# A change to a kernel

A Trainium2 kernel in raw Bass. Each change is traced through the code before it is run; then its result is given, and at the end why.

## The inputs

From the reference program:

~~~python
D_MODEL = 1024
BATCH = 1
SEQ = 256
DEPTH = 1
N_MEM = 256
EPS = 1e-6
FOX_HEADS = 8
FOX_HEAD_DIM = 64
FOX_WIDTH = FOX_HEADS * FOX_HEAD_DIM
Q_BLOCK = 128
GDN_HEADS = 4
GDN_HEAD_DIM = 128
GDN_WIDTH = GDN_HEADS * GDN_HEAD_DIM
CONV_WIDTH = 4
CHUNK = 64
MIX_WIDTH = FOX_WIDTH + GDN_WIDTH
IN_PROJ_SIZES = (FOX_WIDTH, FOX_WIDTH, FOX_WIDTH, FOX_HEADS,
                 GDN_WIDTH, GDN_WIDTH, GDN_WIDTH, GDN_WIDTH, GDN_HEADS, GDN_HEADS)
IN_PROJ_WIDTH = sum(IN_PROJ_SIZES)
SPLIT_POINTS = tuple(np.cumsum(IN_PROJ_SIZES)[:-1].tolist())
MEM_HEADS = 4
MEM_HEAD_DIM = D_MODEL // MEM_HEADS
D_FF = 2816
FFN_RESIDUAL_WEIGHT = 0.5
CONV_WIDTH_2 = D_MODEL
CONV_TAPS = 31
DIFF_HEADS = 8
DIFF_HEAD_DIM = 64
DIFF_V_DIM = 2 * DIFF_HEAD_DIM
QK_WIDTH = DIFF_HEADS * 2 * DIFF_HEAD_DIM
ATTN_WIDTH = DIFF_HEADS * DIFF_V_DIM
ROPE_THETA = 500000.0
ROPE_DIM = DIFF_HEAD_DIM // 4
IN_SIZES = (CONV_WIDTH_2, CONV_WIDTH_2, QK_WIDTH, QK_WIDTH, ATTN_WIDTH, D_MODEL, D_MODEL)
def setup_inputs(seed=0):
    out = dict(first_inputs(seed))
    for name, value in second_inputs(seed + 1).items():
        if name != "x":
            out[name + "_2"] = value
    return out
def setup_inputs(seed=0):
    import zlib
    import numpy as np
    out = dict(_drawn_inputs(seed))
    spreads = {}
    factors = {'ffn1_post_norm': 3.338,
     'gdn_out_norm': 3.304,
     'mix_post_norm': 2.901,
     'mem_pre_norm': 3.858,
     'mem_kv_norm': 2.733,
     'mem_post_norm': 3.343,
     'ffn2_pre_norm': 4.346,
     'ffn2_post_norm': 6.842,
     'norm1_g_2': 6.874,
     'conv_dw_b_2': 64.0,
     'conv_ln_g_2': 43.695,
     'conv_ln_b_2': 64.0,
     'b_pw2_2': 64.0,
     'q_norm_g_2': 8.0,
     'k_norm_g_2': 8.0,
     'lambda_q1_2': 64.0,
     'lambda_k1_2': 64.0,
     'lambda_q2_2': 8.0,
     'lambda_k2_2': 8.0,
     'subln_g_2': 39.775,
     'norm2_g_2': 6.784,
     'router_bias_2': 8.0}
    for name, (base, spread) in spreads.items():
        noise = np.random.default_rng([zlib.crc32(name.encode()), seed]).standard_normal(out[name].shape)
        drawn = base * np.exp(spread * noise) if base else spread * noise
        out[name] = __import__('jax').numpy.asarray(drawn.astype(out[name].dtype))
    for name, factor in factors.items():
        out[name] = (out[name] * factor).astype(out[name].dtype)
    return out
~~~

## The kernel

This version passes the check below. Parts that the changes do not touch are left out, as marked.

~~~python
from contextlib import ExitStack
import math
import numpy as np
import concourse.bass as bass
from concourse import mybir
F32 = mybir.dt.float32
F32R = mybir.dt.float32r
I32 = mybir.dt.int32
ALU = mybir.AluOpType
ACT = mybir.ActivationFunctionType
AX = mybir.AxisListType
P = 128
D = 1024
DC = D // P
S = 256
T = S // P
# ... lines 17 to 20 left out
N_EXP = 64
NS = 4
SLOT = DC * 512 + 2 * D
# ... lines 24 to 29 left out
class Steps:
    def __init__(self, eng, own):
        self.eng, self.own, self.count = eng, own, {}
    def __call__(self, ins, sem=None):
        sem = self.own if sem is None else sem
        self.count[sem.name] = self.count.get(sem.name, 0) + 1
        ins.then_inc(sem, 1)
        self.eng.wait_ge(sem, self.count[sem.name])
class Queue:
    def __init__(self, eng, full, free):
        self.eng, self.full, self.free, self.n = eng, full, free, 0
    def fill(self):
        if self.n >= 8:
            self.eng.wait_ge(self.free, self.n - 7)
        self.n += 1
        return (self.n - 1) % 8
    def take(self):
        self.n += 1
        self.eng.wait_ge(self.full, self.n)
        return (self.n - 1) % 8
    def emptied(self):
        if self.n:
            self.eng.wait_ge(self.free, self.n)
class Banks:
    def __init__(self, eng, full, free, banks):
        self.eng, self.full, self.free, self.banks, self.n = eng, full, free, banks, 0
    def fill(self):
        if self.n >= len(self.banks):
            self.eng.wait_ge(self.free, self.n - len(self.banks) + 1)
        self.n += 1
        return self.banks[(self.n - 1) % len(self.banks)]
    def take(self):
        self.n += 1
        self.eng.wait_ge(self.full, self.n)
        return self.banks[(self.n - 1) % len(self.banks)]
    def emptied(self):
        self.eng.wait_ge(self.free, self.n)
# ... lines 67 to 79 left out
def program(nc, A, out, ctx):
    sems = {}
    def sem(name):
        if name not in sems:
            sems[name] = ctx.enter_context(nc.semaphore(name))
        return sems[name]
    def sb(name, shape, dt=F32):
        return ctx.enter_context(nc.sbuf_tensor(name, shape, dt))
    ring = [sb(f"ring{i}", [P, SLOT]) for i in range(NS)]
    wide = [r[:, 0:DC * 512].rearrange("p (c n) -> p c n", c=DC) for r in ring]
    down = [r[:, DC * 512:SLOT].rearrange("p (f n) -> p f n", f=2) for r in ring]
    h = sb("h", [P, T, D])
    xn = sb("xn", [P, T, D])
    xT = sb("xT", [P, DC, S])
    ident = sb("ident", [P, P])
    tri1 = sb("tri1", [P, 2 * P])
    tri, ones = tri1[:, 0:P], tri1[:, P:2 * P]
# ... lines 97 to 101 left out
    earlier = sb("earlier", [P, 8, 8])
    eps = sb("eps", [P, 1])
    eps4 = sb("eps4", [P, 1])
    stat = sb("stat", [P, 32])
    sm = sb("sm", [P, 528])
# ... lines 107 to 109 left out
    ps = [ctx.enter_context(nc.psum_tensor(f"bank{i}", [P, 512], F32)) for i in range(8)]
    hybrid_gates = nc.dram_tensor("hybrid_gates", [2, P, T, D], F32).ap()
    def view(t, start, shape):
        v = t[:, start:start + int(np.prod(shape))]
        names = "abcd"[:len(shape)]
        if len(shape) > 1:
            v = v.rearrange(f"p ({' '.join(names)}) -> p {' '.join(names)}",
                            **{k: s for k, s in zip(names, shape)})
        return v
# ... lines 119 to 122 left out
    def every(ap, *shape):
        for _ in shape:
            ap = ap.unsqueeze(1)
        return ap.to_broadcast([ap.shape[0], *shape, ap.shape[-1]])
    def along(ap, n):
        ap = ap.unsqueeze(len(ap.shape))
        return ap.to_broadcast([*ap.shape[:-1], n])
    psum_full, psum_free = sem("psum_full"), sem("psum_free")
# ... lines 131 to 144 left out
    class Pe:
# ... lines 146 to 155 left out
        def get(self):
            self.sets += 1
            self.eng.wait_ge(operands_set, self.sets)
        def leave_out(self, n):
            self.q.n += n
            self.eng.sem_inc(psum_full, n)
        def released(self):
            release.append((psum_full, self.q.n))
    class Vec:
# ... lines 165 to 170 left out
        def ask(self):
            self.eng.sem_inc(scalar_in, 1)
        def answer(self):
            self.outs += 1
            self.eng.wait_ge(scalar_out, self.outs)
        def hand(self):
            b = self.q.take()
            handed.append((b, self.q.n))
            return b
        def pass_on(self, n):
            for _ in range(n):
                self.q.n += 1
                passed.append(((self.q.n - 1) % 8, self.q.n))
            self.do.count[psum_free.name] = self.do.count.get(psum_free.name, 0) + n
        def taken_back(self):
            self.eng.wait_ge(psum_free, self.do.count[psum_free.name])
        def give_back(self, n):
            self.eng.sem_inc(psum_free, n)
            self.do.count[psum_free.name] = self.do.count.get(psum_free.name, 0) + n
# ... lines 190 to 197 left out
    class Act:
# ... lines 199 to 203 left out
        def get(self):
            self.ins += 1
            self.eng.wait_ge(scalar_in, self.ins)
        def put(self):
            self.eng.sem_inc(scalar_out, 1)
        def take(self):
            b, full = passed[self.own]
            self.own += 1
            self.eng.wait_ge(psum_full, full)
            return b
        def taken(self):
            self.eng.wait_ge(psum_free, passed[self.own - 1][1])
# ... lines 216 to 218 left out
        def hand(self):
            self.hands += 1
            return handed[self.hands - 1]
        def full(self, hand):
            self.eng.wait_ge(psum_full, hand[1])
            return ps[hand[0]]
# ... lines 225 to 287 left out
    def vec_to_features_shared(v, dst, chunks, gain=None, shift=None):
        for c in range(0, chunks, 2):
# ... lines 290 to 295 left out
            else:
                for k in range(2):
                    one = slice(c + k, c + k + 1)
                    more = (None, ALU.mult) if shift is None else \
# ... lines 300 to 302 left out
            ins.then_inc(psum_free, 1)
            v.do.count[psum_free.name] += 1
        v.taken_back()
    def act_to_features(a, dst, chunks, gain=None, shift=None):
        for c in range(2, chunks, 4):
            b = a.take()
            if gain is None:
                a.eng.activation(dst[:, c:c + 2, :], view(ps[b], 0, (2, S)), ACT.Copy)\
                 .then_inc(psum_free, 1)
            else:
                for k in range(2):
                    one = slice(c + k, c + k + 1)
                    how, more = (ACT.Copy, {}) if shift is None else \
# ... lines 316 to 318 left out
                ins.then_inc(psum_free, 1)
    def pe_tiles_to_features(pe, src, chunks):
        banks = [pe.q.fill() for _ in range(0, chunks, 2)]
        full = pe.q.n
        for t in range(T):
            pe.get()
            for c in range(chunks):
# ... lines 326 to 330 left out
                if t == T - 1 and c % 2:
                    ins.then_inc(psum_full, 1)
        pe.mods_before = None
    def pe_to_features(pe, src, chunks):
        for c in range(0, chunks, 2):
# ... lines 336 to 340 left out
            ins.then_inc(psum_full, 1)
# ... lines 342 to 344 left out
    def pe_tokens(pe, lhs, n=512, bias=None):
        w = wide[pe.slot()]
        for t in range(T):
# ... lines 348 to 353 left out
            ins.then_inc(psum_full, 1)
        pe.released()
    def pe_features(pe, rhs):
        w = wide[pe.slot()]
        for f in range(0, 4, 2):
# ... lines 359 to 364 left out
            ins.then_inc(psum_full, 1)
# ... lines 366 to 382 left out
    class Sp:
        def __init__(self, eng):
            self.eng, self.block = eng, 0
        def load(self, parts):
# ... lines 387 to 390 left out
            pairs = parts(b % NS)
# ... lines 392 to 430 left out
        for k, hand in enumerate(got):
# ... lines 432 to 449 left out
    def pe_ff(pe, tag, n):
# ... lines 451 to 468 left out
        for a, j in rounds(pe.eng, n, PEEL):
# ... lines 470 to 472 left out
            for f in range(2):
                pe.eng.wait_ge(low_set[f], b + 1)
                bank = ps[4 + 2 * (a % 2) + f]
                for k in range(2):
                    for c in range(DC):
                        if a == f == k == c % 2 == 0:
                            pe.get()
                        for i, (w, x) in enumerate(PAIRS):
                            ins = pe.eng.matmul(bank[:, k * S:(k + 1) * S],
# ... lines 482 to 484 left out
                                                skip_group_check=True)
# ... lines 486 to 498 left out
    def vec_cut_first(v, tag, base, p):
        high_set, low_set = ff_weight_sems(tag)
        v.eng.wait_ge(high_set[p], 1)
        v.eng.tensor_tensor(ff_w[p][1][:], raw_piece(base % NS, p), ff_w[p][0][:].bitcast(F32),
                            ALU.subtract).then_inc(low_set[p], 1)
    def act_ff(ac, tag, n, base):
        gu_full, silu_set, hidden_set, down_done = ff_sems(tag)
        high_set, _ = ff_weight_sems(tag)
        def cut(a, j, p):
            s = (base + a) % NS
            high = last_down[0] if p == 2 and a == n - 1 else ff_w[p][0]
            ac.eng.activation(high[:], raw_piece(s, p), ACT.Copy).then_inc(high_set[p], 1)
        def arrived(a, j):
            ac.eng.wait_ge(loaded[(base + a) % NS], 16 * LOADS * ((base + a) // NS + 1 + j))
        for a, j in rounds(ac.eng, n, PEEL):
            b = a + NS * j
            more = a + 1 < n
# ... lines 516 to 530 left out
    def vec_ff(v, tag, n, base):
# ... lines 532 to 534 left out
        def cut(a, j, p):
            v.eng.wait_ge(high_set[p], a + NS * j + 1)
            high, low = last_down if p == 2 and a == n - 1 else ff_w[p]
            v.eng.tensor_tensor(low[:], raw_piece((base + a) % NS, p),
                                high[:].bitcast(F32), ALU.subtract).then_inc(low_set[p], 1)
# ... lines 540 to 641 left out
    def pe_mod_parts(pe, full, fill):
        for n in range(2):
# ... lines 644 to 650 left out
            ins.then_inc(full, 1)
# ... lines 652 to 709 left out
    def mixer():
# ... lines 711 to 806 left out
        def pe_part(pe):
# ... lines 808 to 854 left out
            def scores(t):
# ... lines 856 to 1068 left out
            def product(half):
                for n in range(2):
                    for t in range(T):
                        for c in range(4 * half, 4 * half + 4):
                            ins = mm(ps[banks[2 * n + t]][:], xT[:, c, t * P:(t + 1) * P],
                                     w[n][:, c, :], start=c == 0, stop=c == DC - 1,
                                     skip_group_check=True)
                        if half:
                            ins.then_inc(psum_full, 1)
# ... lines 1078 to 1091 left out
        def vec_part(v):
            e, do, wait = v.eng, v.do, v.eng.wait_ge
            tt, ts, cp = e.tensor_tensor, e.tensor_scalar, e.tensor_copy
# ... lines 1095 to 1212 left out
            for t in range(T):
                kw = (t + 1) * P
                for heads in bank_heads(t, FH):
                    b = mine.take()
                    of = slice(heads[0], heads[-1] + 1, 2)
# ... lines 1218 to 1381 left out
    def memory():
# ... lines 1383 to 1393 left out
        def mem_rows():
            flat = ring[mem_block[0] % NS][:]
# ... lines 1396 to 1398 left out
        def pe_transposes(pe, to):
            left = list(range(0, DC, 2))
            def bank():
# ... lines 1402 to 1412 left out
                ins.then_inc(to.full, 1)
# ... lines 1414 to 1448 left out
        def pe_part(pe):
# ... lines 1450 to 1458 left out
            def last_values(t):
# ... lines 1460 to 1463 left out
                ins.then_inc(psum_full, 1)
# ... lines 1465 to 1473 left out
            for t in range(T):
                for hd in range(0, MH, 2):
# ... lines 1476 to 1481 left out
                    ins.then_inc(psum_full, 1)
# ... lines 1483 to 1487 left out
            for t in range(T):
                pe.get()
                for hd in range(0, MH, 2):
# ... lines 1491 to 1496 left out
                    ins.then_inc(psum_full, 1)
# ... lines 1498 to 1500 left out
            for c in range(0, DC, 2):
# ... lines 1502 to 1507 left out
                ins.then_inc(psum_full, 1)
# ... lines 1509 to 1514 left out
            def take(dst, n):
                for c in range(0, DC, 2):
                    b = v.q.take()
                    do(e.tensor_copy(dst[:, c:c + 2, :], view(ps[b], 0, (2, S))), psum_free)
# ... lines 1519 to 1603 left out
    def hybrid():
# ... lines 1605 to 1673 left out
        def pe_part(pe):
# ... lines 1675 to 1682 left out
            def features(to):
                w = wide[pe.slot()]
                for f in range(0, 4, 2):
# ... lines 1686 to 1691 left out
                    ins.then_inc(to.full, 1)
                release.append((to.full, to.n))
            def tokens(to, w, lhs, t, bias=None):
# ... lines 1695 to 1700 left out
                ins.then_inc(to.full, 1)
# ... lines 1702 to 1714 left out
            def to_features(to, src):
                for c in range(0, DC, 2):
# ... lines 1717 to 1721 left out
                    ins.then_inc(to.full, 1)
            def scores(t):
# ... lines 1724 to 1753 left out
            def y_features(t):
                wait(y_set, t + 1)
                src = y_attn[:, t].rearrange("p (q c) -> p c q", c=DC)
                for c0, to in ((0, to_vec), (4, to_act)):
# ... lines 1758 to 1760 left out
                    ins.then_inc(to.full, 1)
# ... lines 1762 to 1824 left out
        def vec_part(v):
            e, do = v.eng, v.do
            tt, ts, cp, stt = e.tensor_tensor, e.tensor_scalar, e.tensor_copy, \
# ... lines 1828 to 1842 left out
            left = 2 * math.pi
# ... lines 1844 to 1901 left out
            for i in range(2 * T):
# ... lines 1903 to 1911 left out
                do(tt(x1, x1, rot_b[:, i], ALU.subtract))
                do(tt(x2, x2, rot_a[:, i], ALU.add))
            e.sem_inc(qk_ready, 1)
            v.answer()
# ... lines 1916 to 1920 left out
            for c in range(0, HEADS, 2):
                b = mine.take()
                do(cp(qT[:, c:c + 2, :], view(ps[b], 0, (2, S))), vec_free)
            e.sem_inc(qT_set, 1)
            wait(gate_stored, 32)
            for t in range(T):
                for maps in bank_heads(t, MAPS):
# ... lines 1928 to 1930 left out
                    if t:
                        do(cp(dst[:, :, 0:P], got[:, :, 0:P]))
                    do(tt(dst[:, :, t * P:], got[:, :, t * P:], every(causal[:], len(maps)),
                          ALU.add), vec_free)
            for t in range(T):
                do(e.tensor_reduce(mx[:, t], tiles[t], AX.X, ALU.max))
                do(ts(mx[:, t], mx[:, t], -HD ** -0.5, None, ALU.mult))
                v.ask()
            def weigh(t):
# ... lines 1940 to 1942 left out
                do(tt(tiles[t], tiles[t], along(den[:, t], kw), ALU.mult))
                do(tt(tiles[t][:, 0::2, :], tiles[t][:, 0::2, :], tiles[t][:, 1::2, :], ALU.add))
                e.sem_inc(soft_set, 1)
            def keys(t):
                for i in range(0, HEADS * (t + 1), 4):
                    b = mine.take()
                    do(cp(softT[:, i:i + 4, :], view(ps[b], 0, (4, P))), vec_free)
                e.sem_inc(softT_set, 1)
            heads = [y_attn[:, t].rearrange("p (h d) -> p h d", h=HEADS) for t in range(T)]
            def attended(t):
                for c in range(0, D, 512):
                    b = mine.take()
                    do(cp(y_attn[:, t, c:c + 512], ps[b][:]), vec_free)
# ... lines 1956 to 1958 left out
                v.ask()
            def sub_norm(t):
                v.answer()
                do(e.reciprocal(oss[:, t], oss[:, t]))
                do(ts(oss[:, t], oss[:, t], 1.0 - LAMBDA0, None, ALU.mult))
                do(tt(heads[t], heads[t], along(oss[:, t], P), ALU.mult))
                do(tt(heads[t], heads[t], every(sub_g, HEADS), ALU.mult))
# ... lines 1966 to 1974 left out
            def y_features(t):
                b = mine.take()
                do(cp(xT[:, 0:4, t * P:(t + 1) * P], view(ps[b], 0, (4, P))), vec_free)
                e.sem_inc(y_vec, 1)
            for t in range(T):
                v.answer()
                weigh(t)
            keys(0)
            v.ask()
# ... lines 1984 to 1997 left out
            def product(t):
# ... lines 1999 to 2005 left out
                v.ask()
# ... lines 2007 to 2011 left out
        def act_part(a):
            f, do = a.eng.activation, a.do
            act_norm(a, h)
            act_to_features(a, xT, DC, modT[:, 0], modT[:, 1])
            a.get()
            do(f(lam[:, 0:2], lam[:, 0:2], ACT.Exp))
            do(f(trig, ang, ACT.Sin))
            a.put()
            wait = a.eng.wait_ge
            mine = Banks(a.eng, act_full, act_free, ACT_BANKS)
            def evict(dst, src, how=ACT.Copy, **more):
                do(f(dst, src, how, **more), act_free)
            for c in range(0, DC, 2):
                b = mine.take()
                do(f(acc[:, c:c + 2, :], view(ps[b], 0, (2, S)), ACT.Sigmoid), sig_set)
                a.eng.sem_inc(act_free, 1)
                do.count[act_free.name] = do.count.get(act_free.name, 0) + 1
# ... lines 2029 to 2044 left out
            def gates(dst, n):
                for t in range(T):
                    b = mine.take()
                    evict(dst[:, t, n * 512:(n + 1) * 512], ps[b][:], ACT.Sigmoid)
            conv_tokens(0)
            value_columns(0)
            a.get()
            do(f(ss, ss, ACT.Sqrt, bias=eps[:], scale=1.0 / HD))
            a.put()
            value_columns(1)
            conv_tokens(1)
            a.get()
# ... lines 2057 to 2059 left out
            do(f(var, var, ACT.Sqrt, bias=eps[:], scale=1.0 / D))
            a.put()
# ... lines 2062 to 2081 left out
            def exps(t):
                a.get()
# ... lines 2084 to 2086 left out
                a.put()
# ... lines 2088 to 2092 left out
            a.get()
            wait(gate_stored, 32)
            a.eng.dma_start(gate_conv, hybrid_gates[0]).then_inc(gate_back, 16)
            a.get()
            do(f(oss[:, 0], oss[:, 0], ACT.Sqrt, bias=eps[:], scale=1.0 / P))
            a.put()
            a.get()
            do(f(oss[:, 1], oss[:, 1], ACT.Sqrt, bias=eps[:], scale=1.0 / P))
            a.put()
            for t in range(T):
                b = mine.take()
                evict(xT[:, 4:8, t * P:(t + 1) * P], view(ps[b], 0, (4, P)))
# ... lines 2105 to 2118 left out
    def experts():
        GROUPS, PER, TOP_GROUPS, SCALE = 8, 8, 4, 2.5
        SEATS, LANES, STEPS = 32, 4, 32
        COLS = LANES * STEPS
        NOCT = STEPS // 2
# ... lines 2124 to 2141 left out
        turn, e = carve(e, T, COLS)
        turn64, e = carve(e, T, N_EXP)
        seat, e = carve(e, T, COLS, 2)
        count1, e = carve(e, P)
        token1, e = carve(e, S)
        own, e = carve(e, 2, 2)
        sh_sg, e = carve(e, 2, S)
        sh_hid, e = carve(e, 2, S)
        router, e = carve(e, DC, N_EXP)
        gate2 = gainb[1][:]
        s2, b2 = modT[:, 2], modT[:, 3]
        gates, e = carve(e, T, N_EXP)
        scores, e = carve(e, T, N_EXP)
        choice, e = carve(e, T, N_EXP)
        left, e = carve(e, T, N_EXP)
        best, e = carve(e, T, GROUPS, 8)
        more, e = carve(e, T, GROUPS, GROUPS)
        bias64, e = carve(e, N_EXP)
        parts_F, e = carve(e, 2, 512)
        assert e <= BIAS0
        ties, x = carve(tables0, N_EXP)
        order, x = carve(x, N_EXP)
        number, x = carve(x, N_EXP + 2)
# ... lines 2165 to 2172 left out
        gsum, rank, total = view(sm, 0, (T, GROUPS)), view(sm, 16, (T, GROUPS)), \
            view(sm, 32, (T,))
        upto, since, share, start = view(sm, 40, (4,)), view(sm, 44, (1,)), view(sm, 45, (2,)), \
            view(sm, 47, (2, 2))
        rows = view(sm, 64, (2 * COLS,))
        FIELD = 64
        expert_at = sb("step_experts", [1, STEPS], I32)
        fresh = sb("step_new_lanes", [1, STEPS], I32)
        word = sb("step_word", [1, STEPS])
        packed = [x[:].rearrange("p a b -> p (a b)").rearrange("p (c n) -> p c n", c=DC)
                  for x in (xn, xT)]
        router_loaded = sem("router_loaded")
        tokens_high_set, tokens_low_set = sem("tokens_high_set"), sem("tokens_low_set")
        shared_full, shared_silu = sem("shared_gu_full"), sem("shared_silu_set")
        shared_hid, shared_done = sem("shared_hidden_set"), sem("shared_down_done")
        gate2_parts_set = sem("gate2_parts_set")
        mask_set, counts_full, rank_full = sem("expert_mask_set"), sem("counts_full"), \
            sem("expert_rank_full")
# ... lines 2191 to 2196 stand in the diff
        own_full, own_set, seated_set = sem("own_full"), sem("own_set"), sem("seated_set")
        gu_full = sem("step_gu_full")
        silu_set, hid_set = sem("step_silu_set"), sem("step_hid_set")
        hidT_full, hidT_set = sem("step_hidT_full"), sem("step_hidT_set")
        y_full, y_high_set, y_low_set = sem("step_y_full"), sem("y_high_set"), sem("y_low_set")
        routed_done = sem("routed_done")
# ... lines 2203 to 2209 left out
        def pool_part(eng, g, load_bias):
# ... lines 2211 to 2217 left out
            eng.dma_start(router, weight("w_router_2").rearrange("(p c) n -> p c n", c=DC))\
               .then_inc(router_loaded, 16)
            eng.dma_start(bias64, A["router_bias_2"][0].partition_broadcast(P))\
               .then_inc(router_loaded, 16)
        def pe_part(pe):
            mm, tr, wait = pe.eng.matmul, pe.eng.transpose, pe.eng.wait_ge
            for _ in pe_mod_parts(pe, psum_full, pe.q.fill):
                pe.released()
# ... lines 2226 to 2249 stand in the diff
                for c in range(DC):
                    at = slice((2 * k + f) * P, (2 * k + f + 1) * P)
                    ins = mm(ps[4 + f][:, k * S:(k + 1) * S], wide[s][:, c, at], xT[:, c, :],
# ... lines 2253 to 2264 stand in the diff
                for n in range(2):
                    c = 2 * k + n
                    for t in range(T):
                        for x, part in enumerate((tok_high, tok_low)):
                            ins = mm(bank[:, n * 256:(n + 1) * 256], part[:, t, c, :],
                                     picks[q % 2][:, t].rearrange("p m s -> p (m s)"),
                                     start=t == 0 and x == 0, stop=t == T - 1 and x == 1)
                ins.then_inc(pick_full, 1)
            def owners(i):
                for t in range(T):
                    for g in range(LANES):
                        ins = mm(ps[4 + i % 2][SEATS * g:SEATS * (g + 1), 256:258],
                                 picks[i // 2 % 2][:, t, LANES * (i % 2) + g, :].bitcast(F32),
                                 seat[:, t, LANES * i + g, :], start=t == 0, stop=t == T - 1)
                ins.then_inc(own_full, 1)
            def scatter(i, t):
                wait(y_low_set, 2 * (i + 1))
                wait(seated_set, i + 1)
                for n in range(2):
                    for part in (y_high, y_low):
                        mm(ps[2 * t + n][:], seated[i % 2][:, t * P:(t + 1) * P], part[:, n, :],
# ... lines 2286 to 2291 stand in the diff
            for t in range(T):
# ... lines 2293 to 2301 stand in the diff
               stop=True).then_inc(order_full, 1)
# ... lines 2303 to 2318 stand in the diff
                at = slice(t * P, (t + 1) * P)
                mm(ps[6][:, at], turnT[few, at], now, start=True, stop=False)
                mm(ps[6][:, at], ones[few], shift, start=False, stop=True)
# ... lines 2322 to 2331 stand in the diff
            wait(picks_set, 1)
            owners(0)
            for k in range(4):
                if k >= 2:
                    wait(packed_set, k - 1)
                pick(0, k)
            lanes = [slot_of(g) for g in range(LANES)]
            for i in range(STEPS):
                q, half = i // 2, i % 2
                more = q + 1 < NOCT
                wait(packed_set, 4 * (q + 1))
                wait(own_set, i + 1)
                for part in range(4):
                    wait(gu_in[part], 16 * LANES * (i + 1))
                    for c in range(PIECE_C * part, PIECE_C * (part + 1)):
                        for g, s in enumerate(lanes):
                            at = half * P + g * SEATS
                            ins = mm(ps[4 + half][SEATS * g:SEATS * (g + 1), :],
                                     packed[q % 2][:, c, at:at + SEATS], wide[s][:, c, :],
                                     start=c == 0, stop=c == DC - 1, skip_group_check=True)
# ... lines 2352 to 2354 left out
                if more:
# ... lines 2356 to 2362 left out
                if more:
# ... lines 2364 to 2370 left out
                for n in range(2):
                    if more:
                        wait(packed_set, 4 * (q + 1) + 2 * half + n + 1)
                    for j in range(2):
                        for g, s in enumerate(lanes):
                            r = slice(SEATS * g, SEATS * (g + 1))
                            ins = mm(ps[6 + n][r, :], hidT[:, j, r],
                                     down[s][:, j, n * 512:(n + 1) * 512],
                                     start=j == 0, stop=j == 1, skip_group_check=True)
                    ins.then_inc(y_full, 1)
            wait(seated_set, STEPS)
            for n in range(2):
                wait(y_low_set, 2 * STEPS - 1 + n)
                for t in range(T):
                    for part in (y_high, y_low):
                        ins = mm(ps[2 * t + n][:],
                                 seated[(STEPS - 1) % 2][:, t * P:(t + 1) * P], part[:, n, :],
                                 start=False, stop=part is y_low, skip_group_check=True)
                    if n or t:
                        ins.then_inc(routed_done, 1)
        def vec_part(v):
            e, do, wait = v.eng, v.do, v.eng.wait_ge
            tt, ts, cp = e.tensor_tensor, e.tensor_scalar, e.tensor_copy
            v.pass_on(2)
            vec_norm_tile(v, h, 1)
            v.feed()
            v.ask()
            vec_to_features_shared(v, xT, DC, s2, b2)
            v.feed()
# ... lines 2400 to 2436 stand in the diff
            do(ts(number[few], ps[7][few, 128:194], 1.0 / SEATS, 0.5 - 0.5 / SEATS, ALU.mult,
                  ALU.add))
            do(ts(number[few], number[few], ROUND, None, ALU.add))
            do(ts(number[few], number[few], -ROUND, None, ALU.add))
            do(e.scalar_tensor_tensor(ties[few], number[few, 0:N_EXP], of, tri[few, few],
                                      ALU.is_equal, ALU.mult))
# ... lines 2443 to 2465 stand in the diff
            do(tt(gates, scores, left, ALU.mult))
            do(e.tensor_reduce(total, gates, AX.X, ALU.add))
            do(e.reciprocal(total, total))
            do(ts(total, total, SCALE, None, ALU.mult))
            do(tt(gates, gates, along(total, N_EXP), ALU.mult), gates_set)
            wait(experts_full, 1)
            do(cp(rows[0:1], ps[7][0:1, 256:512]))
            first, second = rows[0:1, 0:COLS], rows[0:1, COLS:2 * COLS]
# ... lines 2474 to 2480 left out
            do(tt(second, first, second, ALU.subtract))
            do(ts(first, first, -1.0, 0.0, ALU.add, ALU.max))
            pack_lanes(expert_at, first, float(FIELD))
            do(ts(second, second, 0.0, None, ALU.not_equal))
            pack_lanes(fresh, second, 2.0)
            do(tt(again[few], block[few, 0], block[few, 1], ALU.is_equal))
            do(ts(offset[few], block[few, 0], since[few], -float(SEATS), ALU.subtract, ALU.mult))
            do(e.scalar_tensor_tensor(offset[few], again[few], -4.0 * S, offset[few],
                                      ALU.mult, ALU.add))
            do(tt(offset[few], offset[few], blocks[few, 0], ALU.mult))
# ... lines 2491 to 2496 stand in the diff
                    do(tt(picks[q % 2][:, t], every(count1[:, 0:SEATS], 2 * LANES),
                          along(turn[:, t, at], SEATS), ALU.is_equal),
                       picks_set if t == T - 1 else None)
            def seats(i):
                wait(own_full, i + 1)
                do(cp(own[:, i % 2], ps[4 + i % 2][:, 256:258]), own_set)
                do(ts(seated[i % 2][:], token1, own[:, i % 2, 0:1], None, ALU.is_equal),
                   seated_set)
            wait(seats_full, 1)
# ... lines 2506 to 2514 stand in the diff
                half = i % 2
                wait(silu_set, i + 1)
                do(e.scalar_tensor_tensor(hid, ps[4 + half][:, 256:512], own[:, half, 1:2], sg,
                                          ALU.mult, ALU.mult), hid_set)
                wait(hidT_full, i + 1)
                do(cp(hidT, view(ps[4 + half], 0, (2, P))), hidT_set)
# ... lines 2521 to 2524 left out
                for n in range(2):
                    wait(y_high_set, 2 * i + n + 1)
                    do(tt(y_low[:, n, :], ps[6 + n][:], y_high[:, n, :].bitcast(F32),
                          ALU.subtract), y_low_set)
            vec_gated_product(v, ff_bank, gate2, routed_done)
        def act_part(a):
            f, do, wait = a.eng.activation, a.do, a.eng.wait_ge
            act_norm(a, h)
            for n in range(2):
                do(f(parts_F[:, n, :], ps[a.take()][:], ACT.Copy), gate2_parts_set)
                a.eng.sem_inc(psum_free, 1)
            a.get()
# ... lines 2537 to 2547 stand in the diff
            def pack(n):
                q, k = n // 4, n % 4
                wait(pick_full, n + 1)
                for c in range(2 * k, 2 * k + 2):
                    lo = c % 2 * 256
# ... lines 2553 to 2557 left out
            for i in range(STEPS):
# ... lines 2559 to 2564 left out
                for n in range(2):
                    wait(y_full, 2 * i + n + 1)
                    do(f(y_high[:, n, :], ps[6 + n][:], ACT.Copy), y_high_set)
        def sp_part(sp):
# ... lines 2569 to 2574 left out
            sp.load(lambda s: [(wide[s][:, 0:4, :], sg_[:, 0:4, :]),
                               (wide[s][:, 4:8, :], sg_[:, 4:8, :]), (down[s], sd)])
            def number_at(x, top):
                return sp.eng.value_load(x, min_val=0, max_val=top)
            def piece(g, x, k, **how):
                at = slice(PIECE_C * k, PIECE_C * (k + 1))
                sp.eng.dma_start(wide[slot_of(g)][:, at, :].unsqueeze(1),
                                 gu[bass.ds(x, 1), :, at, :].rearrange("e p c n -> p e c n"),
                                 **how).then_inc(gu_in[k], 16)
            def last(g, x, **how):
                sp.eng.dma_start(down[slot_of(g)].unsqueeze(1),
# ... lines 2586 to 2592 left out
            for g, x in enumerate(here):
# ... lines 2594 to 2596 left out
            for g, x in enumerate(here):
                last(g, x)
            for i in range(1, STEPS):
# ... lines 2600 to 2602 left out
                here = [(x, (new if g == 0 else new >> g) & 1)
                        for g, x in enumerate(experts_of(i))]
                for k in range(4):
                    wait(gu_read[k], i)
                    for g, (x, new) in enumerate(here):
                        piece(g, x, k, cond=new)
                wait(y_full, 2 * i)
                for g, (x, new) in enumerate(here):
# ... lines 2611 to 2617 left out
    def _(eng):
        pe = Pe(eng)
        eng.wait_ge(consts, 1)
        for i, (pe_part, _, _, _) in enumerate(stages):
# ... lines 2622 to 2626 left out
    def _(eng):
# ... lines 2628 to 2630 left out
        for i, (_, vec_part, _, _) in enumerate(stages):
# ... lines 2632 to 2636 left out
    def _(eng):
# ... lines 2638 to 2641 left out
        for i, (_, _, act_part, _) in enumerate(stages):
# ... lines 2643 to 2646 left out
        for t in range(T):
            a.get()
# ... lines 2649 to 2652 left out
    def _(eng):
# ... lines 2654 to 2659 left out
        g(eng.memset(eps[:], EPS))
# ... lines 2661 to 2668 left out
        select(tri, [[1, P]], 0, -1, ALU.is_ge, 0.0)
# ... lines 2670 to 2680 left out
        g(eng.memset(earlier[:], 1.0))
        select(earlier[:], [[1, 8], [-1, 8]], 0, 0, ALU.is_gt, 0.0)
        g(eng.memset(levels[:], 0.0))
        for k in range(LEVELS):
# ... lines 2685 to 2688 left out
            select(part, [[2 * w, P // (2 * w)], [0, w]], w, -1, ALU.is_gt, 0.0)
# ... lines 2690 to 2693 left out
        for k, name in enumerate(gain_order):
# ... lines 2695 to 2726 left out
~~~

## The check

Each version is built for the chip and then run in the instruction-level simulator with its race detector on. The run must end, and the outputs must be finite and agree with the reference within bounds. A version can fail by a data race, a semaphore race, a deadlock, NaN or inf, wrong values, a read of memory that it has not written, or a refusal by the build. The simulator fills memory that was never written with NaN and refuses most reads of bytes that still belong to an earlier tile.

## Change 1, to the kernel above

~~~diff
--- before.py
+++ after.py
@@ -2191,6 +2191,8 @@
         order_set, order_full = sem("expert_order_set"), sem("expert_order_full")
         blocks_set, experts_full, experts_set = sem("blocks_set"), sem("block_experts_full"), \
             sem("block_experts_set")
+        scores_set, logits_read = sem("router_scores_set"), sem("router_bank_read")
+        starts = sb("lane_starts", [P, 4])
         turns_set, gates_set, tables_full = sem("turns_set"), sem("gates_set"), sem("tables_full")
         tables_set, seats_full = sem("tables_set"), sem("block_seats_full")
         picks_set, pick_full, packed_set = sem("picks_set"), sem("pick_full"), sem("packed_set")
@@ -2226,24 +2228,25 @@
             for left_by in ring_left:
                 wait(*left_by)
             pe_tiles_to_features(pe, strided(xn), DC)
-            pe.get()
-            wait(router_loaded, 32)
-            b = pe.q.fill()
-            for t in range(T):
-                for c in range(DC):
-                    ins = mm(ps[b][:, t * N_EXP:(t + 1) * N_EXP], xT[:, c, t * P:(t + 1) * P],
-                             router[:, c, :], start=c == 0, stop=c == DC - 1)
-            mm(ps[b][:, 128:256], ones, tri, start=True, stop=True)
-            ins = mm(ps[b][:, 256:258], tri, ones[:, 0:2], start=True, stop=True)
-            ins.then_inc(psum_full, 1)
-            for n in range(2):
+            def gate2_rows(n):
                 wait(gate2_parts_set, n + 1)
                 b = pe.q.fill()
                 mm(ps[b][:], ident[:, GATE2 + 1:GATE2 + 2].to_broadcast([P, P]),
                    bias_rows[:, n * 512:(n + 1) * 512], start=True, stop=False)
                 mm(ps[b][:], group_heads[:].to_broadcast([P, P]), parts_F[:, n, :], start=False,
                    stop=True).then_inc(psum_full, 1)
-            pe.q.emptied()
+            gate2_rows(0)
+            pe.get()
+            wait(router_loaded, 32)
+            b = pe.q.fill()
+            mm(ps[b][:, 128:256], ones, tri, start=True, stop=True)
+            mm(ps[b][:, 256:258], tri, ones[:, 0:2], start=True, stop=True)
+            for t in range(T):
+                for c in range(DC):
+                    ins = mm(ps[b][:, t * N_EXP:(t + 1) * N_EXP], xT[:, c, t * P:(t + 1) * P],
+                             router[:, c, :], start=c == 0, stop=c == DC - 1)
+            ins.then_inc(psum_full, 1)
+            gate2_rows(1)
             base.append(pe.block)
             s = pe.slot()
             def shared_gu(f, k):
@@ -2253,12 +2256,11 @@
                              start=c == 0, stop=c == DC - 1)
                 if k:
                     ins.then_inc(shared_full, 1)
-            def shared_down(t):
-                for f in range(2):
-                    for n in range(2):
-                        ins = mm(ps[2 * t + n][:], sh_hid[:, f, t * P:(t + 1) * P],
-                                 down[s][:, f, n * 512:(n + 1) * 512], start=f == 0, stop=False,
-                                 skip_group_check=True)
+            def shared_down(t, f):
+                for n in range(2):
+                    ins = mm(ps[2 * t + n][:], sh_hid[:, f, t * P:(t + 1) * P],
+                             down[s][:, f, n * 512:(n + 1) * 512], start=f == 0, stop=False,
+                             skip_group_check=True)
                 return ins
             def pick(q, k):
                 bank = ps[6 + k % 2]
@@ -2286,6 +2288,8 @@
                            start=False, stop=False, skip_group_check=True)
             few = slice(0, N_EXP)
             shared_gu(0, 0)
+            shared_gu(1, 0)
+            pe.q.emptied()
             wait(mask_set, 1)
             for t in range(T):
                 mm(ps[7][:, 128:192], ones, left[:, t], start=t == 0, stop=t == T - 1)
@@ -2293,9 +2297,9 @@
                 ins = mm(ps[7][few, 192:194], left[:, t], ones[:, 0:2], start=t == 0,
                          stop=t == T - 1)
             ins.then_inc(counts_full, 1)
-            mm(ps[5][:, 0:64], tri, left[:, 0], start=True, stop=True)
-            mm(ps[5][:, 64:128], tri, left[:, 1], start=True, stop=False)
-            mm(ps[5][:, 64:128], ones, left[:, 0], start=False, stop=True).then_inc(rank_full, 1)
+            mm(ps[3][:, 0:64], tri, left[:, 0], start=True, stop=True)
+            mm(ps[3][:, 64:128], tri, left[:, 1], start=True, stop=False)
+            mm(ps[3][:, 64:128], ones, left[:, 0], start=False, stop=True).then_inc(rank_full, 1)
             wait(order_set, 1)
             mm(ps[7][few, 200:202], order[few], number[few, N_EXP:N_EXP + 2], start=True, stop=True)
             mm(ps[7][few, 202:204], ones[few, few], number[few, N_EXP:N_EXP + 2], start=True,
@@ -2303,16 +2307,18 @@
             wait(turns_set, 1)
             for t in range(T):
                 tr(ps[6][few, t * P:(t + 1) * P], turn64[:, t], ident[:])
+            shared_gu(0, 1)
             wait(blocks_set, 1)
             mm(ps[7][0:32, 256:512], seat[few, 0, 0, 0:1].to_broadcast([N_EXP, 32]),
                blocks[few].rearrange("p a b c -> p (a b c)"), start=True, stop=True)\
                 .then_inc(experts_full, 1)
-            shared_gu(0, 1)
             wait(gates_set, 1)
             for t in range(T):
                 ins = tr(ps[6][few, S + t * P:S + (t + 1) * P], gates[:, t, :], ident[:])
             ins.then_inc(tables_full, 1)
-            shared_gu(1, 0)
+            shared_gu(1, 1)
+            wait(shared_hid, 1)
+            shared_down(0, 0)
             wait(tables_set, 1)
             now, shift = (x.rearrange("p b c -> p (b c)") for x in (blocks[few, 0], offset[few]))
             for t in range(T):
@@ -2322,10 +2328,10 @@
                 ins = mm(ps[6][:, S + t * P:S + (t + 1) * P], gatesT[few, at], now, start=True,
                          stop=True)
             ins.then_inc(seats_full, 1)
-            shared_gu(1, 1)
+            shared_down(1, 0)
             wait(shared_hid, 2)
-            shared_down(0)
-            shared_down(1).then_inc(shared_done, 1)
+            shared_down(0, 1)
+            shared_down(1, 1).then_inc(shared_done, 1)
             release.append((shared_done, 1))
             wait(tokens_high_set, 1)
             wait(tokens_low_set, 1)
@@ -2400,37 +2406,49 @@
             wait(tokens_high_set, 1)
             do(tt(tok_low[:], xn[:].rearrange("p t (q c) -> p t c q", c=DC),
                   tok_high[:].bitcast(F32), ALU.subtract), tokens_low_set)
-            b = v.q.take()
-            do(cp(left, view(ps[b], 0, (T, N_EXP))))
-            do(cp(count1, ps[b][:, 128:256]))
-            do(cp(seat[:, 0, :, 0], ps[b][:, 256:257].to_broadcast([P, COLS])), psum_free)
-            v.pass_on(2)
-            v.ask()
-            do(cp(token1[:, 0:P], count1))
-            do(ts(token1[:, P:S], count1, float(P), None, ALU.add))
-            do(ts(seat[:, 1, :, 0], seat[:, 0, :, 0], float(P), None, ALU.add))
-            v.answer()
+            v.pass_on(1)
+            logits = v.hand(); print("BANK",logits)
+            v.pass_on(1)
+            for i, at in enumerate((-1.0, -2.0, float(COLS), COLS + 1.0)):
+                do(e.memset(starts[:, i:i + 1], at))
             wait(router_loaded, 32)
+            wait(scores_set, 1)
             do(tt(choice, scores, every(bias64, T), ALU.add))
-            for t in range(T):
-                for g_ in range(GROUPS):
-                    do(e.max(best[:, t, g_, :], choice[:, t, g_ * PER:(g_ + 1) * PER]))
-            do(tt(gsum, best[:, :, :, 0], best[:, :, :, 1], ALU.add))
-            for t in range(T):
-                mine, other = along(gsum[:, t], GROUPS), every(gsum[:, t], GROUPS)
-                do(tt(more[:, t], other, mine, ALU.is_equal))
-                do(tt(more[:, t], more[:, t], earlier[:], ALU.mult))
-                do(tt(left[:, t].rearrange("p (a b) -> p a b", a=GROUPS), other, mine, ALU.is_gt))
-                do(tt(more[:, t], more[:, t],
-                      left[:, t].rearrange("p (a b) -> p a b", a=GROUPS), ALU.add))
+            pairs = choice.rearrange("p t (g e) -> p (t g) e", g=GROUPS)
+            high4, low4 = (view(best.rearrange("p t g e -> p (t g e)"), i * 64, (T * GROUPS, 4))
+                           for i in range(2))
+            flat = more.rearrange("p t a b -> p (t a b)")
+            high2, mid2, low2 = (view(flat, i * 32, (T * GROUPS, 2)) for i in range(3))
+            high1, mid1, low1 = (view(sm, 64 + i * 16, (T * GROUPS,)) for i in range(3))
+            do(tt(high4, pairs[:, :, 0:4], pairs[:, :, 4:8], ALU.max))
+            do(tt(low4, pairs[:, :, 0:4], pairs[:, :, 4:8], ALU.min))
+            do(tt(high2, high4[:, :, 0:2], high4[:, :, 2:4], ALU.max))
+            do(tt(mid2, high4[:, :, 0:2], high4[:, :, 2:4], ALU.min))
+            do(tt(low2, low4[:, :, 0:2], low4[:, :, 2:4], ALU.max))
+            do(tt(low2, low2, mid2, ALU.max))
+            do(tt(high1, high2[:, :, 0], high2[:, :, 1], ALU.max))
+            do(tt(mid1, high2[:, :, 0], high2[:, :, 1], ALU.min))
+            do(tt(low1, low2[:, :, 0], low2[:, :, 1], ALU.max))
+            do(tt(low1, low1, mid1, ALU.max))
+            do(tt(gsum.rearrange("p t g -> p (t g)"), high1, low1, ALU.add))
+            mine = along(gsum, GROUPS)
+            other = gsum.unsqueeze(2).to_broadcast([P, T, GROUPS, GROUPS])
+            before = earlier[:].unsqueeze(1).to_broadcast([P, T, GROUPS, GROUPS])
+            larger = left.rearrange("p t (a b) -> p t a b", a=GROUPS)
+            do(tt(more, other, mine, ALU.is_equal))
+            do(tt(more, more, before, ALU.mult))
+            do(tt(larger, other, mine, ALU.is_gt))
+            do(tt(more, more, larger, ALU.add))
             do(e.tensor_reduce(rank, more, AX.X, ALU.add))
             do(ts(rank, rank, TOP_GROUPS - 0.5, NEG, ALU.is_gt, ALU.mult))
-            for t in range(T):
-                by_group = choice[:, t].rearrange("p (g e) -> p g e", g=GROUPS)
-                do(tt(by_group, by_group, along(rank[:, t], PER), ALU.add))
+            do(tt(pairs, pairs, along(rank.rearrange("p t g -> p (t g)"), PER), ALU.add))
+            for t in range(T):
                 do(e.max(best[:, t, 0, :], choice[:, t]))
                 do(e.match_replace(left[:, t], best[:, t, 0, :], choice[:, t], 2 * NEG))
             do(tt(left, left, choice, ALU.not_equal), mask_set)
+            do(cp(count1, ps[logits][:, 128:256]))
+            do(cp(seat[:, 0, :, 0], ps[logits][:, 256:257].to_broadcast([P, COLS])), logits_read)
+            v.give_back(1)
             few = slice(0, N_EXP)
             of = number[few, N_EXP:N_EXP + 1]
             wait(counts_full, 1)
@@ -2443,23 +2461,23 @@
             do(e.scalar_tensor_tensor(order[few], number[few, 0:N_EXP], of, ties[few],
                                       ALU.is_lt, ALU.add), order_set)
             wait(rank_full, 1)
-            do(tt(turn64, view(ps[5], 0, (T, N_EXP)), left, ALU.mult), turns_set)
+            do(tt(turn64, view(ps[3], 0, (T, N_EXP)), left, ALU.mult), turns_set)
             wait(order_full, 1)
             do(cp(upto[few], ps[7][few, 200:204]))
             for x, per in enumerate((1.0, -1.0)):
                 do(ts(share[few, x:x + 1], upto[few, 2:3], per / COLS, None, ALU.mult))
-            do(tt(since[few], upto[few, 0:1], of, ALU.subtract))
+            do(ts(start[few].rearrange("p b x -> p (b x)"), starts[few], share[few, 0:1],
+                  0.5 / COLS - 0.5, ALU.mult, ALU.add))
             for x in range(2):
                 for back in range(2):
                     lanes = slice(2 * back, 2 * back + 2)
-                    do(ts(start[few, x, back:back + 1], share[few, 0:1],
-                          COLS + x if back else -1.0 - x, 0.5 / COLS - 0.5, ALU.mult, ALU.add))
                     do(ts(block[few, x, :, lanes],
                           count1[few, 0:2 * STEPS].rearrange("p (g s) -> p s g", g=2),
-                          share[few, back:back + 1], start[few, x, back:back + 1], ALU.mult,
+                          share[few, back:back + 1], start[few, back, x:x + 1], ALU.mult,
                           ALU.add))
             do(ts(block[few], block[few], ROUND, None, ALU.add))
             do(ts(block[few], block[few], -ROUND, None, ALU.add))
+            do(tt(since[few], upto[few, 0:1], of, ALU.subtract))
             do(ts(under[few], block[few], upto[few, 0:1], None, ALU.is_lt))
             do(e.scalar_tensor_tensor(blocks[few], block[few], since[few], under[few],
                                       ALU.is_ge, ALU.mult), blocks_set)
@@ -2491,6 +2509,12 @@
             wait(tables_full, 1)
             do(cp(turnT[few], ps[6][few, 0:S]))
             do(cp(gatesT[few], ps[6][few, S:2 * S]), tables_set)
+            do(cp(token1[:, 0:P], count1))
+            do(ts(token1[:, P:S], count1, float(P), None, ALU.add))
+            do(ts(seat[:, 1, :, 0], seat[:, 0, :, 0], float(P), None, ALU.add))
+            for f in range(2):
+                wait(shared_silu, f + 1)
+                do(tt(sh_hid[:, f], sh_sg[:, f], ps[4 + f][:, S:2 * S], ALU.mult), shared_hid)
             def choose(q):
                 at = slice(2 * LANES * q, 2 * LANES * (q + 1))
                 for t in range(T):
@@ -2506,9 +2530,6 @@
             do(cp(turn, view(ps[6], 0, (T, COLS))))
             do(cp(seat[:, :, :, 1], view(ps[6], S, (T, COLS))))
             choose(0)
-            for f in range(2):
-                wait(shared_silu, f + 1)
-                do(tt(sh_hid[:, f], sh_sg[:, f], ps[4 + f][:, S:2 * S], ALU.mult), shared_hid)
             choose(1)
             seats(0)
             for i in range(STEPS):
@@ -2537,11 +2558,12 @@
             act_to_features(a, xT, DC, s2, b2)
             do(f(tok_high[:], xn[:].rearrange("p t (q c) -> p t c q", c=DC), ACT.Copy),
                tokens_high_set)
-            a.get()
-            do(f(scores, left, ACT.Sigmoid))
-            a.put()
-            for n in range(2):
+            def gate2_rows(n):
                 f(gate2[:, n * 512:(n + 1) * 512], ps[a.take()][:], ACT.Copy).then_inc(psum_free, 1)
+            gate2_rows(0)
+            do(f(stat[:, 30:31], eps[:], ACT.Sigmoid))
+            do(f(scores, view(a.full(a.hand()), 0, (T, N_EXP)), ACT.Sigmoid), scores_set)
+            gate2_rows(1)
             for k in range(2):
                 wait(shared_full, k + 1)
                 do(f(sh_sg[:, k], ps[4 + k][:, 0:S], ACT.Silu), shared_silu)
~~~

### Trace

1. Hunks in order.
 - 2191: new semaphores `scores_set`, `logits_read`; new SBUF tensor `starts` [128, 4].
 - 2226: PE queue order becomes gate-2 half 0, router bank, gate-2 half 1. In the router bank, the two constant products go before the logits. `pe.q.emptied()` leaves.
 - 2253: `shared_down(t)` becomes `shared_down(t, f)`.
 - 2286: `shared_gu(1, 0)` moves up and `pe.q.emptied()` follows it. Ranks move from `ps[5]` to `ps[3]`.
 - 2303 and 2322: the shared products are respread, with a new wait on `shared_hid`.
 - 2400: Vector hands the router bank to ScalarE, and the group top-2 becomes max/min trees. `count1` and `seat` are copied late.
 - 2443: ranks are read from `ps[3]`; `start` comes from `starts`; `since` moves.
 - 2491 and 2506: `token1`, `seat[:, 1]` and `sh_hid` move.
 - 2537: ScalarE reads the logits directly.

2. Do the three engines agree on queue numbers? Let N be the PE count on entry. `pe_mod_parts` makes fills N+1 and N+2, and the transposes N+3 to N+6. PE then fills N+7 (gate half 0), N+8 (router) and N+9 (gate half 1). Vector runs `v.pass_on(1)`, `v.hand()`, `v.pass_on(1)`: N+7 passed, N+8 handed, N+9 passed. ScalarE does `a.take()`, `a.full(a.hand())`, `a.take()` in that order. The numbers agree. The added `print("BANK",logits)` runs at build time and emits nothing.

3. Does `psum_free` still balance? ScalarE adds one per gate half. Vector adds one through `v.give_back(1)`, issued after `do` has waited for both copies out of the router bank. The total is N+9, which is what `emptied` awaits. Vector's own count gains 1+1+1, also three. Fills N+8 and N+9 wait for N and N+1. PE's `pe.get()` for xT already follows `v.taken_back()`, which awaited N+6, so those waits are met by known increments. Fill N+7 comes before that get and waits for only N-1. It rests on earlier stages having freed their banks; their queue endings are left out.

4. The removed `v.ask()`/`v.answer()` go with the removed `a.get()`/`a.put()`. One scalar_in and one scalar_out disappear on each side. The replacements are `scores_set` (ScalarE increments after its read; Vector has `wait(scores_set, 1)`) and the psum_full wait in `full`. Vector touches the router bank only after `scores_set`, so ScalarE and Vector do not read that bank together.

5. Router bank flags: 128:256 starts and stops, then 256:258, then t=0 and t=1 each accumulate over eight c. Each start clears the bank's bits, but no group is open across another's start, and the Trainium skill states that the clear touches bits and leaves data. All values survive.

6. `shared_gu(0, 0)` and `shared_gu(1, 0)` write `ps[4][:, 0:256]` and `ps[5][:, 0:256]` before `pe.q.emptied()`. Could bank 4 or 5 still hold a queued result? The outstanding banks are (N+6)%8, (N+7)%8 and (N+8)%8. With N a multiple of 8 these are 6, 7 and 0, and banks 4 and 5 held N+5 and N+6, whose frees PE has observed. With N mod 8 in 4 to 7 one of them would be 4 or 5, and the write would race a read. N comes from left-out stages. The printed lines neither close this nor show a failure; it remains the principal risk.

7. Ranks in `ps[3]`: written after `emptied` and `mask_set`, read by Vector after `rank_full`. The next writer is `shared_down(1, 0)`, which PE issues after `wait(turns_set, 1)`, and `turns_set` rises on that very read. Closed.

8. Shared products: `shared_gu(0, 1)` and `(1, 1)` raise `shared_full` to 1 and 2. ScalarE raises `shared_silu` after each; Vector raises `tables_set`, then `shared_hid` 1 and 2. PE awaits `shared_hid` 1, then `tables_set`, sets `seats_full`, then awaits `shared_hid` 2. Vector awaits `seats_full` only after both hids. No cycle appears. While Vector reads `ps[4]` or `ps[5]`, PE writes banks 0 to 3 and 6. `owners(0)` enters `ps[4]` after `picks_set`, later than the hid reads.

9. `shared_down` flags: f=0 starts banks 0, 1 and later 2, 3; f=1 continues with start False. No other group is interleaved in those banks, since ranks finished in bank 3 first. The scatter then accumulates as before.

10. Top-2 trees. `high4`/`low4` occupy floats 0–63 and 64–127 of `best` (128 floats); `high2`, `mid2`, `low2` occupy 0–95 of `more` (128). `high1`, `mid1`, `low1` sit at `sm` 64–111, before `rows` is written there. For two ordered pairs, the second largest is max(min of highs, max of lows), which is what `low2` and `low1` compute. Each step waits through `do`. `more` and `best` are rewritten only after the trees are read.

11. Four-axis operands: `mine[a,b]=gsum[a]`, `other[a,b]=gsum[b]`, `earlier` repeated over t. Three free axes suit `tensor_tensor`; the Trainium skill gives it three 3-D patterns, and the `tok_low` subtraction already uses that many. `larger` writes all of `left` before it is read, so losing the old logits copy in `left` matters to nobody.

12. `starts` holds -1, -2, 128, 129. Flattened `start[b, x]` takes index 2b+x: back 0 gives -1-x, back 1 gives COLS+x. The readers now use `start[few, back, x:x + 1]`, which agrees. `since` is set before its next reader, the `blocks` product.

13. Late copies: `count1` and `seat[:, 0, :, 0]` precede the first block computation and the PE read after `blocks_set`. `token1` and `seat[:, 1]` precede `choose(0)`, whose `picks_set` gates `owners`. No unwritten read is found.

14. ScalarE's warm-up Sigmoid writes `stat[:, 30:31]`. Other users of that column are in left-out lines. In gate half 0, `parts_F` is covered by `gate2_parts_set`. The load of `bias_rows` is not printed, and that product no longer follows the `router_loaded` wait; nothing printed shows it unwaited.

15. Weighing: counts, handshakes, arithmetic and buffer order all close. The riskiest new access is the early write of banks 4 and 5. It is safe by the frees behind `v.taken_back()` if N is aligned to a low residue, which the visible lines do not settle. No fault follows from the printed code, so the forecast is a pass, with a PSUM race in step 6 as the chief alternative.

Verdict before the run: it passes the check (chance of passing: 66 in 100).

### Result

The version failed with a semaphore race.

~~~text
SemaphoreRace: Activation (I-11356) increments semaphore 101:psum_free from 62 to 63 and is not ordered after DVE (I-9544)'s wait for it >= 62, which can be met by DVE (I-9539) (incremented it to 59), DVE (I-9542) (incremented it to 61) and also by DVE (I-9539) (incremented it to 59) and this update: on hardware the wait may pass after either.
~~~

## Trying a fix

The message says that Activation's raise of `psum_free` to 63 can stand in for an increment counted by DVE's wait for 62. That wait is `v.taken_back()`. With N = 56, 57 and 58 are the gate parts, and the four transpose banks bring 62, two freed by DVE (59 and 61), two by Activation. Moving `gate2_rows(0)` ahead of `pe.get()` on PE lets ScalarE free N+7 without any order after Vector's frees. The wait may then pass before a Vector copy into `xT` has landed. The free must follow all 62 increments. `a.taken()` waits for `passed[self.own - 1][1]`, here N+6 = 62; placed on ScalarE, it keeps PE's early product. The half-1 and router frees already follow `pe.get()`.

~~~diff
--- before.py
+++ after.py
@@ -2561,4 +2561,5 @@
             def gate2_rows(n):
                 f(gate2[:, n * 512:(n + 1) * 512], ps[a.take()][:], ACT.Copy).then_inc(psum_free, 1)
+            a.taken()
             gate2_rows(0)
             do(f(stat[:, 30:31], eps[:], ACT.Sigmoid))
~~~

ScalarE now raises 63 only after seeing 62, so every increment that Vector's wait counts comes first. The added wait needs nothing from PE's later products and cannot close a cycle. Vector's `give_back` follows `scores_set`, hence follows this wait too. Totals stay at N+9, and N = 56 leaves banks 4 and 5 free. What remains is a second fault hidden in left-out users of `gate2`, `stat` or `sm`; a pass is more likely. Chance of passing: 85 in 100.

The patched version passed the check.

The run confirms that ScalarE's half-0 free is now ordered; the patched version was not run on a chip. That `a.taken()` waits here for N+6 rests on the `passed` entries made for the transpose banks in left-out lines of `vec_to_features_shared`; the message's DVE increments to 59 and 61 fit it. The patch cures the fault and keeps PE's early product. ScalarE's half-0 eviction can no longer overlap Vector's last `xT` copies.

Two corrections. "Moving `gate2_rows(0)` ahead of `pe.get()`" set it off only together with ScalarE's removed `a.get()`. "The free must follow all 62 increments" is too strong: following Vector's wait would do.

## Why change 1 failed

The deciding rule belongs to a wait for at least a count: an increment that it did not count is safe when ordered after the wait, or after the increments that the wait counted. Before the change, `pe.get()` and ScalarE's `a.get()`, whose `v.ask()` came after `taken_back`, each gave the first order.

A chip is exposed too: the Trainium skill's PSUM page says sequencer instructions do not wait for earlier engine work to complete.

The trace in hindsight. Step 3 is where it went wrong. It checked that the total is "N+9, which is what `emptied` awaits" and that `taken_back` "awaited N+6", but treated a reached count as proof of which increments reached it. It never asked whether N+7's increment could come early, although it noted that fill N+7 "comes before that get".

Step 4 balanced the removed `v.ask()`/`v.answer()` and `a.get()`/`a.put()` and named replacements, but judged those only for the router bank. The diff shows `gate2_rows(0)` ahead of either replacement.

Step 6's concern is answered by the message: N+6 = 62 gives N = 56, so the outstanding banks are 6, 7 and 0, and 4 and 5 are free once `taken_back` is sound. In the failing version its "whose frees PE has observed" was too strong for the same reason as step 3: Vector's second eviction, N+5 = 61, reads bank 4. Step 8's list of the banks that PE writes is also short, harmlessly: `shared_gu(1, 1)` can write bank 5 while Vector reads bank 4. The patched version keeps the early write of banks 4 and 5. Step 15 repeats the error: the handshakes did not all close, and the unordered free did follow from the printed code.

To carry over. When a change removes a handshake, or moves work ahead of one, between engines that increment one counting semaphore by one, check every wait for at least a count on it that is not already met by known increments: each increment that the wait did not count must be ordered after that wait or after the increments that it counted. Balanced totals do not show this.
